# A change to a kernel

A Trainium2 kernel in Tile. Each change is traced through the code before it is run; then its result is given, and at the end why.

## The inputs

From the reference program:

~~~python
D_MODEL = 2048
BATCH = 1
SEQ = 512
DEPTH = 1
CHUNK = 64
QUERY_BLOCK = 128
D_MIX = D_MODEL
SB_WIDTH = D_MIX // 2
SB_HEADS = 8
SB_HEAD_DIM = SB_WIDTH // SB_HEADS
GLA_VALUE_WIDTH = D_MIX - SB_WIDTH
GLA_HEADS = 4
GLA_KEY_WIDTH = GLA_VALUE_WIDTH // 2
GLA_HEAD_K = GLA_KEY_WIDTH // GLA_HEADS
GLA_HEAD_V = GLA_VALUE_WIDTH // GLA_HEADS
GLA_GATE_RANK = 16
GLA_GATE_TAU = 16.0
NORM_EPS = 1e-6
SPLIT_SIZES = (SB_WIDTH, SB_WIDTH, SB_WIDTH, SB_WIDTH,
               GLA_KEY_WIDTH, GLA_KEY_WIDTH, GLA_VALUE_WIDTH,
               GLA_VALUE_WIDTH, GLA_GATE_RANK)
IN_WIDTH = sum(SPLIT_SIZES)
kernel_name = "hybrid_stickbreaking_gla_block"
_drawn_inputs = setup_inputs
def setup_inputs(seed: int = 0) -> dict:
    key = jax.random.key(seed)
    ks = jax.random.split(key, 11)
    f32 = jnp.float32
    x = jax.random.normal(ks[0], (BATCH, SEQ, D_MODEL), f32)
    norm_gain = 1.0 + 0.02 * jax.random.normal(ks[1], (DEPTH, D_MODEL), f32)
    w_in = jax.random.normal(ks[2], (DEPTH, D_MODEL, IN_WIDTH), f32) * D_MODEL ** -0.5
    sb_q_gain = 1.0 + 0.02 * jax.random.normal(ks[3], (DEPTH, SB_HEAD_DIM), f32)
    sb_k_gain = 1.0 + 0.02 * jax.random.normal(ks[4], (DEPTH, SB_HEAD_DIM), f32)
    sb_o_gain = 1.0 + 0.02 * jax.random.normal(ks[5], (DEPTH, SB_WIDTH), f32)
    gla_w_alpha = jax.random.normal(ks[6], (DEPTH, GLA_GATE_RANK, GLA_KEY_WIDTH), f32) * GLA_GATE_RANK ** -0.5
    gla_b_alpha = 0.1 * jax.random.normal(ks[7], (DEPTH, GLA_KEY_WIDTH), f32)
    gla_o_gain = 1.0 + 0.02 * jax.random.normal(ks[8], (DEPTH, GLA_VALUE_WIDTH), f32)
    w_out = jax.random.normal(ks[9], (DEPTH, D_MIX, D_MODEL), f32) * (0.5 * D_MIX ** -0.5)
    return {"x": x, "norm_gain": norm_gain, "w_in": w_in, "sb_q_gain": sb_q_gain,
            "sb_k_gain": sb_k_gain, "sb_o_gain": sb_o_gain, "gla_w_alpha": gla_w_alpha,
            "gla_b_alpha": gla_b_alpha, "gla_o_gain": gla_o_gain, "w_out": w_out}
def setup_inputs(seed=0):
    import zlib
    import numpy as np
    out = dict(_drawn_inputs(seed))
    spreads = {}
    factors = {'norm_gain': 5.157,
     'sb_q_gain': 8.0,
     'sb_k_gain': 8.0,
     'sb_o_gain': 8.0,
     'gla_b_alpha': 6.373,
     'gla_o_gain': 8.0}
    for name, (base, spread) in spreads.items():
        noise = np.random.default_rng([zlib.crc32(name.encode()), seed]).standard_normal(out[name].shape)
        drawn = base * np.exp(spread * noise) if base else spread * noise
        out[name] = __import__('jax').numpy.asarray(drawn.astype(out[name].dtype))
    for name, factor in factors.items():
        out[name] = (out[name] * factor).astype(out[name].dtype)
    return out
~~~

## The kernel

This version passes the check below. Lines that stand in the diff are not repeated here, as marked.

~~~python
from contextlib import ExitStack
import concourse.bass as bass
import concourse.tile as tile
from concourse import mybir
from concourse._compat import with_exitstack
F32 = mybir.dt.float32
F32R = mybir.dt.float32r
AF = mybir.ActivationFunctionType
ALU = mybir.AluOpType
PSUM = bass.MemoryType.PSUM
P = 128
S = 512
D = 2048
NK = D // P
NB = S // P
KU = 2
NU = NK // KU
NG_IN = 14
NG_OUT = 4
SBH = 8
GH = 4
RANK = 16
EPS = 1e-6
# ... lines 24 to 35 stand in the diff
    work = ctx.enter_context(tc.tile_pool(name="work", bufs=1))
    small = ctx.enter_context(tc.tile_pool(name="small", bufs=1))
# ... lines 38 to 49 stand in the diff
        return small.tile([P, n], F32, name=name, tag=f"sm{n}", bufs=16)
    def urgent():
        return tc.high_priority(offset=URGENT)
    turn = [0]
    def evac(dst, src, scale=None):
        turn[0] ^= 1
        if turn[0]:
            if scale is None:
                nc.scalar.copy(dst, src)
            else:
                nc.scalar.activation(dst, src, AF.Copy, scale=scale)
        elif scale is None:
            nc.vector.tensor_copy(dst, src)
        else:
            nc.vector.tensor_scalar(dst, src, scale, None, ALU.mult)
    def blocked(ap, n=NB):
        return ap.rearrange("p (b c) -> p b c", b=n)
    def spread(ap, n, c):
        return ap.rearrange("p (b o) -> p b o", o=1).broadcast_to([P, n, c])
    def weight_unit(src, tag):
        with urgent():
            st = wpool.tile([P, KU, S], F32, name=f"st_{tag}", tag="st", bufs=2)
            nc.sync.dma_start(st, src)
            hi = wpool.tile([P, KU, S], F32R, name=f"hi_{tag}", tag="hi", bufs=3)
            nc.scalar.copy(hi, st)
# ... lines 75 to 83 stand in the diff
                    k = u * KU + i
                    js = slice(j * P, (j + 1) * P)
                    first, last = k == 0, k == NK - 1
                    if tmajor:
                        terms = [(a_hi[k][:, js], hi[:, i, :]), (a_hi[k][:, js], lo[:, i, :]),
                                 (a_lo[k][:, js], hi[:, i, :])]
                    else:
# ... lines 91 to 124 stand in the diff
        nc.scalar.activation(y, y, AF.Exp, scale=-0.5)
        t = sm(f"t_{tag}", n)
        nc.vector.tensor_tensor(t, y, y, ALU.mult)
        nc.vector.scalar_tensor_tensor(t, t, -0.5, v, ALU.mult, ALU.mult)
        r = sm(f"r_{tag}", n)
        nc.vector.scalar_tensor_tensor(r, t, 1.5, y, ALU.add, ALU.mult)
        return r
    def rstd_of(ss, n, d, tag):
# ... lines 133 to 252 stand in the diff
                nc.vector.tensor_scalar(t, kvs[b], gm[h][:, b:b + 1], None, ALU.mult)
            else:
# ... lines 255 to 260 stand in the diff
            o = ptile(f"o{h}_{half}")
            for c in range(2):
# ... lines 263 to 271 stand in the diff
                b = half * 2 + c
# ... lines 273 to 299 stand in the diff
            with urgent():
                evac(t, acc[j])
            for h in range(4):
                junk = work.tile([P, P], F32, name=f"jq_{tag}{j}{h}", tag="junkq", bufs=1)
                nc.scalar.activation(junk, t[:, h * P:(h + 1) * P], AF.Square,
                                     accum_out=ss[:, j * 4 + h:j * 4 + h + 1])
            ns.append(t)
        v = sm(f"v_{tag}", 16)
        nc.vector.tensor_tensor(blocked(v), blocked(ss), spread(rstd2, NB, 4), ALU.mult)
        nc.vector.tensor_scalar(v, v, EPS, None, ALU.add)
        r = rsqrt(v, 16, tag)
# ... lines 311 to 325 stand in the diff
        nc.vector.tensor_tensor(lo, t, hi.bitcast(F32), ALU.subtract)
        return hi, lo, t
# ... lines 328 to 340 stand in the diff
        nc.scalar.activation(e, e, AF.Ln, bias=1.0)
        sp = e
        nc.vector.scalar_tensor_tensor(sp, ps, 0.0, e, ALU.max, ALU.add)
        for d in diag:
            ds = slice(d * P, (d + 1) * P)
            nc.gpsimd.affine_select(out=sp[:, ds], in_=sp[:, ds], compare_op=ALU.is_gt, fill=0.0,
                                    base=0, pattern=[[-1, P]], channel_multiplier=1)
        cs = wk(f"cs_{tag}")
        nc.vector.tensor_tensor_scan(cs[:, ::-1], rst[:, ::-1], sp[:, ::-1], 0.0, ALU.mult, ALU.add)
        nc.vector.tensor_tensor(cs, ps, cs, ALU.subtract)
        for d in diag:
            ds = slice(d * P, (d + 1) * P)
# ... lines 353 to 373 stand in the diff
            junk = work.tile([P, P], F32, name=f"ja{h}{tb}", tag="junkq", bufs=1)
# ... lines 375 to 413 stand in the diff
        for j in range(4):
            et = e0 + j
            z = wk(f"gz{et}")
            with urgent():
                nc.vector.tensor_tensor(z, acc[j], rbc, ALU.mult)
            e = wk(f"ge{et}")
            nc.scalar.activation(e, z, AF.Abs)
            nc.scalar.activation(e, e, AF.Exp, scale=-1.0)
            nc.scalar.activation(e, e, AF.Ln, bias=1.0)
# ... lines 423 to 445 stand in the diff
    t = w.reshape(NK, P, n, S)
    if order is not None:
        t = t[order]
    t = t.reshape(NU, KU, P, n, S).transpose(3, 0, 2, 1, 4)
    return np.ascontiguousarray(t)
def kernel(x, norm_gain, w_in, sb_q_gain, sb_k_gain, sb_o_gain, gla_w_alpha,
           gla_b_alpha, gla_o_gain, w_out):
    import numpy as np
    import concourse.bacc as bacc
    from concourse.bass_utils import run_bass_kernel_spmd
    a = np.asarray
    w = a(w_in)[0]
    rows = [a(norm_gain)[0].reshape(16, P), a(sb_q_gain)[0].reshape(1, P), a(sb_k_gain)[0].reshape(1, P),
            a(sb_o_gain)[0].reshape(8, P), a(gla_b_alpha)[0].reshape(4, P), a(gla_o_gain)[0].reshape(8, P)]
    arrays = {
        "x": np.ascontiguousarray(a(x)[0]),
        "xT": np.ascontiguousarray(a(x)[0].T),
        "w_in": _tiled(w[:, :NG_IN * S]),
        "w_lr": np.ascontiguousarray(w[:, NG_IN * S:].reshape(NK, P, RANK).transpose(1, 0, 2)),
        "w_alpha": np.ascontiguousarray(a(gla_w_alpha)[0]),
        "vecs": np.ascontiguousarray(np.concatenate(rows, 0).T),
        "w_out": _tiled(a(w_out)[0], list(range(8, 16)) + list(range(8))),
    }
    nc = bacc.Bacc("TRN2", target_bir_lowering=False, num_devices=1)
    args = [nc.dram_tensor(f"in_{k}", v.shape, mybir.dt.from_np(v.dtype), kind="ExternalInput").ap()
            for k, v in arrays.items()]
    o = nc.dram_tensor("out_0", (S, D), F32, kind="ExternalOutput").ap()
    with tile.TileContext(nc) as tc:
        body(tc, *args, o)
    r = run_bass_kernel_spmd(nc, [{f"in_{k}": v for k, v in arrays.items()}], core_ids=[0])
    return r.results[0]["out_0"].reshape(1, S, D)
~~~

## The check

Each version is built for the chip and then run in the instruction-level simulator with its race detector on. The run must end, and the outputs must be finite and agree with the reference within bounds. A version can fail by a data race, a semaphore race, a deadlock, NaN or inf, wrong values, a read of memory that it has not written, or a refusal by the build. The simulator fills memory that was never written with NaN and refuses most reads of bytes that still belong to an earlier tile. Tile gives a tile its slot at its first write; tiles of one tag take their slots in the order in which the code first writes them, while other ready work may be reordered; a deadlock over slots is found when the kernel is built.

## Change 1, to the kernel above

~~~diff
--- before.py
+++ after.py
@@ -24,12 +24,40 @@
 INV_TAU = 1.0 / 16.0
 HD_SCALE = float(P) ** -0.5
 V_NG, V_GQ, V_GK, V_GO, V_BA, V_GGO, NV = 0, 16, 17, 18, 26, 30, 38
-NWK, NRING = 10, 26
+NWK, NWT, NRING = 8, 6, 26
 URGENT = 1500
+LAT_W = 12.0
+class Sides:
+    def __init__(self):
+        self.t = 0.0
+        self.chains = []
+    def spawn(self, gen):
+        c = [gen, None, self.t]
+        self.chains.append(c)
+        self.advance(c)
+    def advance(self, c):
+        try:
+            y = next(c[0])
+        except StopIteration:
+            self.chains.remove(c)
+            return
+        c[1], c[2] = (y, self.t) if callable(y) else (None, self.t + y)
+    def step(self):
+        for c in self.chains:
+            if c[2] <= self.t and (c[1] is None or c[1]()):
+                self.advance(c)
+                return
+    def until(self, cond):
+        while not cond():
+            t = self.t
+            self.step()
+            if self.t == t:
+                self.t += 0.5
+    def idle(self):
+        return not self.chains
 @with_exitstack
 def body(ctx: ExitStack, tc: tile.TileContext, x, xT, w_in, w_lr, w_alpha, vecs, w_out, out):
     nc = tc.nc
-    nc.scalar.preload_act_table_set("natural_log_exp_and_others")
     const = ctx.enter_context(tc.tile_pool(name="const", bufs=1))
     hpool = ctx.enter_context(tc.tile_pool(name="hpool", bufs=1))
     wpool = ctx.enter_context(tc.tile_pool(name="wpool", bufs=1))
@@ -38,12 +66,29 @@
     ring = ctx.enter_context(tc.tile_pool(name="ring", bufs=1))
     pacc = ctx.enter_context(tc.tile_pool(name="pacc", bufs=4, space=PSUM))
     pside = ctx.enter_context(tc.tile_pool(name="pside", bufs=4, space=PSUM))
+    ctx.enter_context(tc.manual_schedule(engines={mybir.EngineType.PE}))
+    side = Sides()
+    def mm(o, l, r, **kw):
+        n = r.free_size()
+        slow = 4.0 if l.dtype == F32 or n < 256 else 1.0
+        side.t += n * slow * 0.422e-3
+        nc.tensor.matmul(o, l, r, **kw)
+    def transpose(o, i):
+        side.t += 0.109
+        nc.tensor.transpose(o, i, ident)
     def ptile(name):
         return pside.tile([P, S], F32, name=name, tag="side")
     def wk(name, dt=F32):
         return work.tile([P, S], dt, name=name, tag="wk", bufs=NWK)
+    held = [0]
     def rt(name, dt=F32):
+        held[0] += 1
+        assert held[0] <= NRING, name
         return ring.tile([P, S], dt, name=name, tag="ring", bufs=NRING)
+    def drop(n):
+        held[0] -= n
+    def room(n):
+        return lambda: held[0] + n <= NRING
     def spl(name):
         return work.tile([P, S], F32R, name=name, tag="spl", bufs=8)
     def sm(name, n):
@@ -75,9 +120,11 @@
             lo = wpool.tile([P, KU, S], F32R, name=f"lo_{tag}", tag="lo", bufs=3)
             nc.vector.tensor_tensor(lo, st, hi.bitcast(F32), ALU.subtract)
         return hi, lo
-    def product(src, a_hi, a_lo, tmajor, tag):
+    def product(src, a_hi, a_lo, tmajor, tag, before=None):
         acc = [pacc.tile([P, S], F32, name=f"acc_{tag}_{j}", tag="acc") for j in range(4)]
         for u in range(NU):
+            if before is not None:
+                before(u)
             hi, lo = weight_unit(src[u], f"{tag}_{u}")
             for j in range(4):
                 for i in range(KU):
@@ -91,34 +138,36 @@
                         terms = [(hi[:, i, js], a_hi[k]), (hi[:, i, js], a_lo[k]),
                                  (lo[:, i, js], a_hi[k])]
                     for n, (l, r) in enumerate(terms):
-                        nc.tensor.matmul(acc[j], l, r, start=first and n == 0, stop=last and n == 2)
+                        mm(acc[j], l, r, start=first and n == 0, stop=last and n == 2)
+                if u < NU - 1 or j == 3:
+                    side.step()
         return acc
+    with urgent():
+        nc.scalar.preload_act_table_set("natural_log_exp_and_others")
     vec = const.tile([P, NV], F32, name="vec")
-    nc.scalar.dma_start(vec, vecs)
+    with urgent():
+        nc.scalar.dma_start(vec, vecs)
     h_hi = [hpool.tile([P, S], F32R, name=f"h_hi{k}") for k in range(NK)]
     h_lo = [hpool.tile([P, S], F32R, name=f"h_lo{k}") for k in range(NK)]
-    with urgent():
-        for k in range(NK):
-            xk = rt(f"xk{k}")
-            nc.scalar.dma_start(xk, xT[k * P:(k + 1) * P, :])
-            g = vec[:, V_NG + k:V_NG + k + 1]
-            nc.scalar.activation(h_hi[k], xk, AF.Copy, scale=g)
-            nc.vector.scalar_tensor_tensor(h_lo[k], xk, g, h_hi[k].bitcast(F32), ALU.mult, ALU.subtract)
+    def load_h(u):
+        with urgent():
+            for k in range(u * KU, (u + 1) * KU):
+                xk = ring.tile([P, S], F32, name=f"xk{k}", tag="ring", bufs=NRING)
+                nc.sync.dma_start(xk, xT[k * P:(k + 1) * P, :])
+                g = vec[:, V_NG + k:V_NG + k + 1]
+                nc.scalar.activation(h_hi[k], xk, AF.Copy, scale=g)
+                nc.vector.scalar_tensor_tensor(h_lo[k], xk, g, h_hi[k].bitcast(F32), ALU.mult, ALU.subtract)
     ident = const.tile([P, P], F32, name="ident")
     nc.gpsimd.memset(ident, 1.0)
     nc.gpsimd.affine_select(out=ident, in_=ident, compare_op=ALU.is_equal, fill=0.0,
                             base=0, pattern=[[-1, P]], channel_multiplier=1)
-    ones = const.tile([P, S], F32, name="ones")
-    nc.gpsimd.memset(ones, 1.0)
-    blk = const.tile([P, S], F32, name="blk")
-    nc.gpsimd.memset(blk, 1.0)
-    nc.gpsimd.memset(blocked(blk)[:, :, 0:1], 0.0)
-    rstB = const.tile([P, S], F32, name="rstB")
-    nc.gpsimd.memset(rstB, 1.0)
-    nc.gpsimd.memset(rstB[:, 383:384], 0.0)
-    rstC = const.tile([P, S], F32, name="rstC")
-    nc.gpsimd.memset(rstC, 1.0)
-    nc.gpsimd.memset(rstC[:, 255:256], 0.0)
+    runs = const.tile([P, 2 * S], F32, name="runs")
+    nc.gpsimd.memset(runs, 1.0)
+    nc.gpsimd.memset(runs[:, S - 1:S], 0.0)
+    whole = runs[:, S:2 * S]
+    rstB = runs[:, P:P + S]
+    rstC = runs[:, 2 * P:2 * P + S]
+    ones = runs[:, S:S + P]
     def rsqrt(v, n, tag):
         y = sm(f"y_{tag}", n)
         nc.scalar.activation(y, v, AF.Ln)
@@ -133,120 +182,143 @@
         v = sm(f"v_{tag}", n)
         nc.vector.tensor_scalar(v, ss, 1.0 / d, EPS, ALU.mult, ALU.add)
         return rsqrt(v, n, tag)
-    ss16 = sm("ssx", 16)
-    for j in range(NB):
-        for i in range(4):
-            xt = rt(f"xt{j}_{i}")
-            nc.gpsimd.dma_start(xt, x[j * P:(j + 1) * P, i * S:(i + 1) * S])
-            nc.scalar.activation(xt, xt, AF.Square, accum_out=ss16[:, j * 4 + i:j * 4 + i + 1])
-    ss4 = sm("ssx4", NB)
-    nc.vector.tensor_reduce(ss4, blocked(ss16), mybir.AxisListType.X, ALU.add)
     rstd = const.tile([P, NB], F32, name="rstd")
-    nc.vector.tensor_copy(rstd, rstd_of(ss4, NB, D, "x"))
     rstd2 = const.tile([P, NB], F32, name="rstd2")
-    nc.vector.scalar_tensor_tensor(rstd2, rstd, 1.0 / P, rstd, ALU.mult, ALU.mult)
     rbc = const.tile([P, S], F32, name="rbc")
-    ps = ptile("rbc_ps")
-    for j in range(NB):
-        dg = work.tile([P, P], F32, name=f"dg{j}", tag="dg", bufs=2)
-        nc.vector.tensor_scalar(dg, ident, rstd[:, j:j + 1], None, ALU.mult)
-        nc.tensor.matmul(ps[:, j * P:(j + 1) * P], ones[:, 0:P], dg, start=True, stop=True)
-    nc.vector.tensor_copy(rbc, ps)
-    def by_token(src, tag):
-        acc = product(src, h_hi, h_lo, True, tag)
+    gqs = const.tile([P, 1], F32, name="gqs")
+    gk = vec[:, V_GK:V_GK + 1]
+    def x_norm():
+        ss16 = sm("ssx", 16)
+        for j in range(NB):
+            for i in range(4):
+                xt = wk(f"xt{j}_{i}")
+                nc.sync.dma_start(xt, x[j * P:(j + 1) * P, i * S:(i + 1) * S])
+                nc.scalar.activation(xt, xt, AF.Square, accum_out=ss16[:, j * 4 + i:j * 4 + i + 1])
+        ss4 = sm("ssx4", NB)
+        nc.vector.tensor_reduce(ss4, blocked(ss16), mybir.AxisListType.X, ALU.add)
+        nc.vector.tensor_copy(rstd, rstd_of(ss4, NB, D, "x"))
+        nc.vector.scalar_tensor_tensor(rstd2, rstd, 1.0 / P, rstd, ALU.mult, ALU.mult)
+        nc.vector.tensor_scalar(gqs, vec[:, V_GQ:V_GQ + 1], HD_SCALE, None, ALU.mult)
+        dgs = []
+        for j in range(NB):
+            dg = work.tile([P, P], F32, name=f"dg{j}", tag="dg", bufs=2)
+            nc.vector.tensor_scalar(dg, ident, rstd[:, j:j + 1], None, ALU.mult)
+            dgs.append(dg)
+            if j % 2:
+                yield 22.0 if j == 1 else 1.0
+                if j == 1:
+                    ps = ptile("rbc_ps")
+                for jj in (j - 1, j):
+                    mm(ps[:, jj * P:(jj + 1) * P], ones, dgs[jj], start=True, stop=True)
+        nc.vector.tensor_copy(rbc, ps)
+        done.add("rbc")
+    done = set()
+    qe, ke, gm = [], [], []
+    def decays():
+        lr_st = wk("lr_st")
+        nc.sync.dma_start(lr_st[:, 0:NK * RANK], w_lr)
+        wa = rt("wa")
+        nc.gpsimd.memset(wa, 0.0)
+        nc.sync.dma_start(wa[0:RANK, :], w_alpha)
+        nc.sync.dma_start(wa[RANK:2 * RANK, :], w_alpha)
+        blk = rt("blk")
+        nc.gpsimd.memset(blk, 1.0)
+        nc.gpsimd.memset(blocked(blk)[:, :, 0:1], 0.0)
+        lws = []
+        for q in range(4):
+            lw = spl(f"lr_w{q}")
+            nc.gpsimd.memset(lw.bitcast(F32), 0.0)
+            lw4 = blocked(lw)
+            src = lr_st[:, q * 4 * RANK:(q + 1) * 4 * RANK].rearrange("p (k r) -> p k r", k=4)
+            nc.scalar.copy(lw4[:, :, 0:RANK], src)
+            nc.vector.tensor_tensor(lw4[:, :, RANK:2 * RANK], src, lw4[:, :, 0:RANK].bitcast(F32), ALU.subtract)
+            lws.append(lw)
+        yield 8.0
+        yield lambda: "rbc" in done
+        ps = ptile("lr_ps")
+        for k in range(NK):
+            w = lws[k // 4][:, (k % 4) * P:(k % 4 + 1) * P]
+            mm(ps, w, h_hi[k], start=k == 0, stop=False)
+            mm(ps, w, h_lo[k], start=False, stop=k == NK - 1)
+            if k % 4 == 3 and k < NK - 1:
+                yield 0.0
+        lrT = wk("lrT")
+        nc.vector.tensor_tensor(lrT, ps, rbc, ALU.mult)
+        yield 2.5
+        for h in range(GH):
+            ps = ptile(f"lg{h}")
+            mm(ps, wa[:, h * P:(h + 1) * P], lrT, start=True, stop=True)
+            lg = wk(f"lgs{h}")
+            nc.scalar.activation(lg, ps, AF.Identity, bias=vec[:, V_BA + h:V_BA + h + 1])
+            e = wk(f"lge{h}")
+            nc.scalar.activation(e, lg, AF.Abs)
+            nc.scalar.activation(e, e, AF.Exp, scale=-1.0)
+            nc.scalar.activation(e, e, AF.Ln, bias=1.0)
+            nc.vector.scalar_tensor_tensor(lg, lg, 0.0, e, ALU.min, ALU.subtract)
+            cum = e
+            nc.vector.tensor_tensor_scan(cum, blk, lg, 0.0, ALU.mult, ALU.add)
+            mid = blocked(cum)[:, :, 63:64]
+            am = sm(f"amid{h}", NB)
+            nc.scalar.activation(am.rearrange("p (b o) -> p b o", o=1), mid, AF.Exp, scale=INV_TAU)
+            cp = lg
+            nc.vector.tensor_tensor(blocked(cp), blocked(cum), mid.broadcast_to([P, NB, P]), ALU.subtract)
+            qe_h, ke_h = rt(f"qe{h}"), rt(f"ke{h}")
+            nc.scalar.activation(qe_h, cp, AF.Exp, scale=INV_TAU)
+            nc.scalar.activation(ke_h, cp, AF.Exp, scale=-INV_TAU)
+            g = sm(f"gm{h}", 3)
+            nc.vector.tensor_tensor(g.rearrange("p (b o) -> p b o", o=1), blocked(qe_h)[:, 0:3, P - 1:P],
+                                    am[:, 1:4].rearrange("p (b o) -> p b o", o=1), ALU.mult)
+            nc.vector.scalar_tensor_tensor(qe_h, qe_h, HD_SCALE, rbc, ALU.mult, ALU.mult)
+            nc.vector.tensor_tensor(ke_h, ke_h, rbc, ALU.mult)
+            qe.append(qe_h), ke.append(ke_h), gm.append(g)
+            if h == GH - 1:
+                drop(2)
+            if h < GH - 1:
+                yield 3.0
+        done.add("decays")
+    def by_token(src, tag, before=None):
+        acc = product(src, h_hi, h_lo, True, tag, before)
         v = []
+        side.until(room(NB))
         for j in range(NB):
             t = rt(f"{tag}_{j}")
             with urgent():
                 evac(t, acc[j], rstd[:, j:j + 1])
             v.append(t)
         return v
-    gv = [by_token(w_in[10], "gv0")]
-    lr_st = wk("lr_st")
-    nc.scalar.dma_start(lr_st[:, 0:NK * RANK], w_lr)
-    wa = rt("wa")
-    nc.gpsimd.memset(wa, 0.0)
-    nc.scalar.dma_start(wa[0:RANK, :], w_alpha)
-    nc.scalar.dma_start(wa[RANK:2 * RANK, :], w_alpha)
-    ps = ptile("lr_ps")
-    for q in range(4):
-        lw = wk(f"lr_w{q}", F32R)
-        nc.gpsimd.memset(lw.bitcast(F32), 0.0)
-        lw4 = blocked(lw)
-        src = lr_st[:, q * 4 * RANK:(q + 1) * 4 * RANK].rearrange("p (k r) -> p k r", k=4)
-        nc.scalar.copy(lw4[:, :, 0:RANK], src)
-        nc.vector.tensor_tensor(lw4[:, :, RANK:2 * RANK], src, lw4[:, :, 0:RANK].bitcast(F32), ALU.subtract)
-        for i in range(4):
-            k = q * 4 + i
-            nc.tensor.matmul(ps, lw[:, i * P:(i + 1) * P], h_hi[k], start=k == 0, stop=False)
-            nc.tensor.matmul(ps, lw[:, i * P:(i + 1) * P], h_lo[k], start=False, stop=k == NK - 1)
-    lrT = wk("lrT")
-    nc.vector.tensor_tensor(lrT, ps, rbc, ALU.mult)
-    qe, ke, gm = [], [], []
-    for h in range(GH):
-        ps = ptile(f"lg{h}")
-        nc.tensor.matmul(ps, wa[:, h * P:(h + 1) * P], lrT, start=True, stop=True)
-        lg = wk(f"lgs{h}")
-        nc.scalar.activation(lg, ps, AF.Identity, bias=vec[:, V_BA + h:V_BA + h + 1])
-        e = wk(f"lge{h}")
-        nc.scalar.activation(e, lg, AF.Abs)
-        nc.scalar.activation(e, e, AF.Exp, scale=-1.0)
-        nc.scalar.activation(e, e, AF.Ln, bias=1.0)
-        nc.vector.scalar_tensor_tensor(lg, lg, 0.0, e, ALU.min, ALU.subtract)
-        cum = e
-        nc.vector.tensor_tensor_scan(cum, blk, lg, 0.0, ALU.mult, ALU.add)
-        mid = blocked(cum)[:, :, 63:64]
-        am = sm(f"amid{h}", NB)
-        nc.scalar.activation(am.rearrange("p (b o) -> p b o", o=1), mid, AF.Exp, scale=INV_TAU)
-        cp = lg
-        nc.vector.tensor_tensor(blocked(cp), blocked(cum), mid.broadcast_to([P, NB, P]), ALU.subtract)
-        qe_h, ke_h = rt(f"qe{h}"), rt(f"ke{h}")
-        nc.scalar.activation(qe_h, cp, AF.Exp, scale=INV_TAU)
-        nc.scalar.activation(ke_h, cp, AF.Exp, scale=-INV_TAU)
-        g = sm(f"gm{h}", 3)
-        nc.vector.tensor_tensor(g.rearrange("p (b o) -> p b o", o=1), blocked(qe_h)[:, 0:3, P - 1:P],
-                                am[:, 1:4].rearrange("p (b o) -> p b o", o=1), ALU.mult)
-        nc.vector.scalar_tensor_tensor(qe_h, qe_h, HD_SCALE, rbc, ALU.mult, ALU.mult)
-        nc.vector.tensor_tensor(ke_h, ke_h, rbc, ALU.mult)
-        qe.append(qe_h), ke.append(ke_h), gm.append(g)
-    gv.append(by_token(w_in[11], "gv1"))
-    onT = [None] * 16
     def decayed(src, f, tag):
         acc = product(src, h_hi, h_lo, False, tag)
         r = []
+        side.until(room(1))
         for h in range(GH):
             t = rt(f"{tag}d{h}")
             with urgent():
                 nc.vector.tensor_tensor(t, acc[h], f[h], ALU.mult)
+            drop(1)
             r.append(t)
         return r
-    ki = decayed(w_in[9], ke, "gk")
-    kin = []
-    for h in range(GH):
+    onT = [None] * 16
+    def gla_keys(h, kin):
+        yield 3.0
+        yield room(1)
         ps = ptile(f"kt{h}")
         for b in range(NB - 1):
             bs = slice(b * P, (b + 1) * P)
-            nc.tensor.transpose(ps[:, bs], ki[h][:, bs], ident)
+            transpose(ps[:, bs], ki[h][:, bs])
         t = rt(f"kin{h}")
         nc.vector.tensor_copy(t[:, :3 * P], ps[:, :3 * P])
-        kin.append(t)
-    qd = decayed(w_in[8], qe, "gq")
+        kin[h] = t
     def gla_head(h):
         v = gv[h // 2]
         vs = slice((h % 2) * 256, (h % 2) * 256 + 256)
-        ps = ptile(f"sc{h}")
-        for b in range(NB):
-            bs = slice(b * P, (b + 1) * P)
-            nc.tensor.matmul(ps[:, bs], ki[h][:, bs], qd[h][:, bs], start=True, stop=True)
-        sc = wk(f"scT{h}")
-        nc.scalar.copy(sc, ps)
-        nc.gpsimd.affine_select(out=blocked(sc), in_=blocked(sc), compare_op=ALU.is_ge, fill=0.0,
-                                base=0, pattern=[[0, NB], [1, P]], channel_multiplier=-1)
-        m = [None]
+        yield 3.0
+        yield lambda: h < 2 or onT[8 + 2 * (h - 2)] is not None
         kv0, kv1 = ptile(f"kv{h}_0"), ptile(f"kv{h}_1")
         kvs = [kv0[:, 0:256], kv0[:, 256:512], kv1[:, 0:256]]
         for b in range(3):
-            nc.tensor.matmul(kvs[b], kin[h][:, b * P:(b + 1) * P], v[b][:, vs], start=True, stop=True)
+            mm(kvs[b], kin[h][:, b * P:(b + 1) * P], v[b][:, vs], start=True, stop=True)
+        drop(1)
+        m = [None]
         for b in range(3):
             t = work.tile([P, 256], F32, name=f"m{h}_{b}", tag="mst", bufs=4)
             if b == 0:
@@ -255,6 +327,17 @@
                 nc.vector.tensor_tensor(t, kvs[b], m[b], ALU.add)
                 nc.vector.tensor_scalar(t, t, gm[h][:, b:b + 1], None, ALU.mult)
             m.append(t)
+        yield 0.0
+        ps = ptile(f"sc{h}")
+        for b in range(NB):
+            bs = slice(b * P, (b + 1) * P)
+            mm(ps[:, bs], ki[h][:, bs], qd[h][:, bs], start=True, stop=True)
+        drop(1)
+        sc = wk(f"scT{h}")
+        nc.scalar.copy(sc, ps)
+        nc.gpsimd.affine_select(out=blocked(sc), in_=blocked(sc), compare_op=ALU.is_ge, fill=0.0,
+                                base=0, pattern=[[0, NB], [1, P]], channel_multiplier=-1)
+        yield 6.0
         ss = sm(f"sso{h}", NB)
         on = []
         for half in range(2):
@@ -263,9 +346,9 @@
                 b = half * 2 + c
                 bs = slice(b * P, (b + 1) * P)
                 oc = o[:, c * 256:(c + 1) * 256]
-                nc.tensor.matmul(oc, sc[:, bs], v[b][:, vs], start=True, stop=b == 0)
+                mm(oc, sc[:, bs], v[b][:, vs], start=True, stop=b == 0)
                 if b > 0:
-                    nc.tensor.matmul(oc, qd[h][:, bs], m[b], start=False, stop=True)
+                    mm(oc, qd[h][:, bs], m[b], start=False, stop=True)
             t = wk(f"on{h}_{half}")
             evac(t, o)
             for c in range(2):
@@ -273,27 +356,28 @@
                 junk = work.tile([P, 256], F32, name=f"jo{h}_{b}", tag="junk", bufs=1)
                 nc.scalar.activation(junk, t[:, c * 256:(c + 1) * 256], AF.Square, accum_out=ss[:, b:b + 1])
             on.append(t)
+            if half == 0:
+                yield 0.0
+        drop(5 if h % 2 else 1)
         r = rstd_of(ss, NB, 256, f"o{h}")
         for half in range(2):
             nc.vector.tensor_tensor(blocked(on[half], 2), blocked(on[half], 2),
                                     spread(r[:, half * 2:half * 2 + 2], 2, 256), ALU.mult)
+        yield 10.0
+        yield room(2)
         for e in range(2):
             ps = ptile(f"ot{h}_{e}")
             for b in range(NB):
-                nc.tensor.transpose(ps[:, b * P:(b + 1) * P],
-                                    on[b // 2][:, (b % 2) * 256 + e * P:(b % 2) * 256 + (e + 1) * P], ident)
+                transpose(ps[:, b * P:(b + 1) * P],
+                          on[b // 2][:, (b % 2) * 256 + e * P:(b % 2) * 256 + (e + 1) * P])
             t = rt(f"gonT{h}_{e}")
             et = h * 2 + e
             evac(t, ps, vec[:, V_GGO + et:V_GGO + et + 1])
             onT[8 + et] = t
-    for h in range(GH):
-        gla_head(h)
-    gqs = const.tile([P, 1], F32, name="gqs")
-    nc.vector.tensor_scalar(gqs, vec[:, V_GQ:V_GQ + 1], HD_SCALE, None, ALU.mult)
-    gk = vec[:, V_GK:V_GK + 1]
-    def qk_normed(src, gain, tag):
+    def normed(src, gain, tag, ts):
         acc = product(src, h_hi, h_lo, True, tag)
         ns = []
+        side.until(room(NB))
         ss = sm(f"ss_{tag}", 16)
         for j in range(NB):
             t = rt(f"n_{tag}{j}")
@@ -311,15 +395,19 @@
         nc.vector.tensor_tensor(blocked(r), blocked(r), spread(rstd, NB, 4), ALU.mult)
         for j in range(NB):
             nc.vector.tensor_tensor(blocked(ns[j]), blocked(ns[j]), spread(r[:, j * 4:j * 4 + 4], 4, P), ALU.mult)
-        ts = []
-        for h in range(4):
-            ps = ptile(f"T_{tag}{h}")
-            for j in range(NB):
-                nc.tensor.transpose(ps[:, j * P:(j + 1) * P], ns[j][:, h * P:(h + 1) * P], ident)
-            t = rt(f"t_{tag}{h}")
-            evac(t, ps, gain)
-            ts.append(t)
-        return ts
+        def turned():
+            yield 16.0
+            for h in range(4):
+                yield room(1)
+                ps = ptile(f"T_{tag}{h}")
+                for j in range(NB):
+                    transpose(ps[:, j * P:(j + 1) * P], ns[j][:, h * P:(h + 1) * P])
+                t = rt(f"t_{tag}{h}")
+                evac(t, ps, gain)
+                ts.append(t)
+                yield 0.0
+            drop(4)
+        side.spawn(turned())
     def split(t, tag):
         hi, lo = spl(f"hi_{tag}"), spl(f"lo_{tag}")
         nc.vector.tensor_copy(hi, t)
@@ -328,13 +416,13 @@
     def scores(ps, q, k, tb):
         (qh, ql, qf), (kh, kl, kf) = q, k
         if tb == 0:
-            nc.tensor.matmul(ps, qf[:, 0:P], kf[:, 0:P], start=True, stop=True)
+            mm(ps, qf[:, 0:P], kf[:, 0:P], start=True, stop=True)
             return
         ts, n = slice(tb * P, (tb + 1) * P), (tb + 1) * P
-        nc.tensor.matmul(ps, qh[:, ts], kh[:, :n], start=True, stop=False)
-        nc.tensor.matmul(ps, qh[:, ts], kl[:, :n], start=False, stop=False)
-        nc.tensor.matmul(ps, ql[:, ts], kh[:, :n], start=False, stop=True)
-    def weights(ps, diag, rst, tag):
+        mm(ps, qh[:, ts], kh[:, :n], start=True, stop=False)
+        mm(ps, qh[:, ts], kl[:, :n], start=False, stop=False)
+        mm(ps, ql[:, ts], kh[:, :n], start=False, stop=True)
+    def weights(ps, diag, rst, tag, w):
         e = wk(f"e_{tag}")
         nc.scalar.activation(e, ps, AF.Abs)
         nc.scalar.activation(e, e, AF.Exp, scale=-1.0)
@@ -353,21 +441,67 @@
             nc.gpsimd.affine_select(out=cs[:, ds], in_=cs[:, ds], compare_op=ALU.is_gt, fill=-1e30,
                                     base=0, pattern=[[-1, P]], channel_multiplier=1)
         nc.scalar.activation(cs, cs, AF.Exp)
+        yield LAT_W
         pt = ptile(f"wT_{tag}")
         for b in range(4):
             bs = slice(b * P, (b + 1) * P)
-            nc.tensor.transpose(pt[:, bs], cs[:, bs], ident)
-        w = wk(f"w_{tag}")
+            transpose(pt[:, bs], cs[:, bs])
         evac(w, pt)
-        return w
-    def head_out(h, wts, v):
+    live = [0, 0]
+    def attention(g, qT, kT, v):
+        yield lambda: len(kT) == 4 and len(qT) == 4 and len(v) == 4
+        def bank(ps, diag, rst, tag, ready):
+            live[0] += 1
+            live[1] += 1
+            w = work.tile([P, S], F32, name=f"w_{tag}", tag="wT", bufs=NWT)
+            yield from weights(ps, diag, rst, tag, w)
+            live[0] -= 1
+            ready.append(w)
+        def blocks(w, lo, n):
+            return [w[:, (lo + i) * P:(lo + i + 1) * P] for i in range(n)]
+        def outs(h, n, c, ab):
+            yield lambda: len(c) == 1 and len(ab) == 2
+            yield 2.5
+            wts = [blocks(ab[1], 3, 1), blocks(c[0], 2 * n, 2), blocks(ab[1], 0, 3), blocks(ab[0], 0, 4)]
+            yield from head_out(h, wts, v, 2 + n)
+        free = lambda: live[0] < 3 and live[1] < NWT
+        for hp in range(2):
+            qk = []
+            for n in range(2):
+                h = 2 * hp + n
+                qk.append((split(qT[h], f"q{g}{h}"), split(kT[h], f"k{g}{h}")))
+            yield 4.0
+            yield free
+            ps = ptile(f"zC{g}{hp}")
+            for n in range(2):
+                scores(ps[:, n * 256:(n + 1) * 256], *qk[n], 1)
+            c = []
+            side.spawn(bank(ps, [1, 3], rstC, f"C{g}{hp}", c))
+            for n in range(2):
+                t = f"{g}{hp}{n}"
+                ab = []
+                yield free
+                ps = ptile(f"zA{t}")
+                scores(ps, *qk[n], 3)
+                side.spawn(bank(ps, [3], whole, f"A{t}", ab))
+                yield free
+                ps = ptile(f"zB{t}")
+                scores(ps[:, 0:384], *qk[n], 2)
+                scores(ps[:, 384:512], *qk[n], 0)
+                drop(2)
+                side.spawn(bank(ps, [2, 3], rstB, f"B{t}", ab))
+                side.spawn(outs(4 * g + 2 * hp + n, n, c, ab))
+    def head_out(h, wts, v, frees):
         hs = slice((h % 4) * P, (h % 4 + 1) * P)
         ps = ptile(f"a{h}")
         ss = sm(f"ssa{h}", 4)
         for tb in range(NB):
             ts = slice(tb * P, (tb + 1) * P)
             for sb in range(tb + 1):
-                nc.tensor.matmul(ps[:, ts], wts[tb][sb], v[sb][:, hs], start=sb == 0, stop=sb == tb)
+                mm(ps[:, ts], wts[tb][sb], v[sb][:, hs], start=sb == 0, stop=sb == tb)
+        live[1] -= frees
+        if h % 4 == 3:
+            drop(4)
         an = wk(f"an{h}")
         evac(an, ps)
         for tb in range(NB):
@@ -375,39 +509,36 @@
             nc.scalar.activation(junk, an[:, tb * P:(tb + 1) * P], AF.Square, accum_out=ss[:, tb:tb + 1])
         r = rstd_of(ss, 4, P, f"a{h}")
         nc.vector.tensor_tensor(blocked(an), blocked(an), spread(r, NB, P), ALU.mult)
+        yield 9.0
+        yield room(1)
         pt = ptile(f"aT{h}")
         for tb in range(NB):
             ts = slice(tb * P, (tb + 1) * P)
-            nc.tensor.transpose(pt[:, ts], an[:, ts], ident)
+            transpose(pt[:, ts], an[:, ts])
         t = rt(f"aonT{h}")
         evac(t, pt, vec[:, V_GO + h:V_GO + h + 1])
         onT[h] = t
-    def blocks(w, lo, n):
-        return [w[:, (lo + i) * P:(lo + i + 1) * P] for i in range(n)]
+    def start(u):
+        load_h(u)
+        if u == 2:
+            side.spawn(x_norm())
+        elif u == 4:
+            side.spawn(decays())
+    gv = [by_token(w_in[10], "gv0", start)]
+    gv.append(by_token(w_in[11], "gv1"))
+    ki = decayed(w_in[9], ke, "gk")
+    kin = [None] * GH
+    for h in range(GH):
+        side.spawn(gla_keys(h, kin))
+    qd = decayed(w_in[8], qe, "gq")
+    for h in range(GH):
+        side.spawn(gla_head(h))
     for g in range(2):
-        qT = qk_normed(w_in[0 + g], gqs, f"q{g}")
-        kT = qk_normed(w_in[2 + g], gk, f"k{g}")
-        v = by_token(w_in[4 + g], f"sv{g}")
-        for hp in range(2):
-            hh = (2 * hp, 2 * hp + 1)
-            wts = [[None] * 4, [None] * 4]
-            psc = ptile(f"zC{g}{hp}")
-            for n in range(2):
-                t = f"{g}{hp}{n}"
-                q, k = split(qT[hh[n]], f"q{t}"), split(kT[hh[n]], f"k{t}")
-                ps = ptile(f"zA{t}")
-                scores(ps, q, k, 3)
-                wts[n][3] = blocks(weights(ps, [3], ones, f"A{t}"), 0, 4)
-                ps = ptile(f"zB{t}")
-                scores(ps[:, 0:384], q, k, 2)
-                scores(ps[:, 384:512], q, k, 0)
-                w = weights(ps, [2, 3], rstB, f"B{t}")
-                wts[n][2], wts[n][0] = blocks(w, 0, 3), blocks(w, 3, 1)
-                scores(psc[:, n * 256:(n + 1) * 256], q, k, 1)
-            w = weights(psc, [1, 3], rstC, f"C{g}{hp}")
-            wts[0][1], wts[1][1] = blocks(w, 0, 2), blocks(w, 2, 2)
-            for n in range(2):
-                head_out(4 * g + 2 * hp + n, wts[n], v)
+        qT, kT, v = [], [], []
+        normed(w_in[0 + g], gqs, f"q{g}", qT)
+        normed(w_in[2 + g], gk, f"k{g}", kT)
+        side.spawn(attention(g, qT, kT, v))
+        v.extend(by_token(w_in[4 + g], f"sv{g}"))
     m_hi, m_lo = [None] * 16, [None] * 16
     for gi, e0 in ((12, 8), (13, 12), (6, 0), (7, 4)):
         acc = product(w_in[gi], h_hi, h_lo, False, f"g{gi}")
@@ -423,23 +554,31 @@
             nc.vector.scalar_tensor_tensor(e, z, 0.0, e, ALU.min, ALU.subtract)
             nc.scalar.activation(e, e, AF.Exp)
             nc.vector.tensor_tensor(e, z, e, ALU.mult)
+            assert onT[et] is not None, et
             nc.vector.tensor_tensor(e, e, onT[et], ALU.mult)
+            drop(1)
             hi = rt(f"mh{et}", F32R)
             lo = rt(f"ml{et}", F32R) if et >= 8 else spl(f"ml{et}")
             nc.scalar.copy(hi, e)
             nc.vector.tensor_tensor(lo, e, hi.bitcast(F32), ALU.subtract)
             m_hi[et], m_lo[et] = hi, lo
+    assert side.idle()
     order = [8, 9, 10, 11, 12, 13, 14, 15, 0, 1, 2, 3, 4, 5, 6, 7]
     mh, ml = [m_hi[i] for i in order], [m_lo[i] for i in order]
     for g in range(NG_OUT):
         cs = slice(g * S, (g + 1) * S)
-        acc = product(w_out[g], mh, ml, True, f"o{g}")
+        xr = []
+        def residual(u):
+            if 2 <= u < 2 + NB:
+                j = u - 2
+                t = wk(f"xr{g}_{j}")
+                tc.keep_in_program_order(nc.sync.dma_start(t, x[j * P:(j + 1) * P, cs]))
+                xr.append(t)
+        acc = product(w_out[g], mh, ml, True, f"o{g}", residual)
         for j in range(NB):
-            xr = wk(f"xr{g}_{j}")
-            nc.scalar.dma_start(xr, x[j * P:(j + 1) * P, cs])
             with urgent():
-                nc.vector.tensor_tensor(xr, acc[j], xr, ALU.add)
-            nc.sync.dma_start(out[j * P:(j + 1) * P, cs], xr)
+                nc.vector.tensor_tensor(xr[j], acc[j], xr[j], ALU.add)
+            nc.scalar.dma_start(out[j * P:(j + 1) * P, cs], xr[j])
 def _tiled(w, order=None):
     import numpy as np
     n = w.shape[1] // S
~~~

### Trace

1. Hunks in order.
- `NWK` 10→8, `NWT` 6 added; class `Sides`; the preload moves.
- `manual_schedule` for PE, wrappers `mm` and `transpose`, ring counter `held` with `drop` and `room`.
- `product` gains `before` and calls `side.step()`.
- `load_h` replaces the up-front h load; xk keeps tag ring but is not counted.
- `runs` replaces ones, rstB and rstC; blk becomes a ring tile.
- `x_norm`, `decays`, `gla_keys`, `gla_head`, `turned`, `weights`, `attention`, `bank`, `outs` and `head_out` become generators. Tag wT is added, and lr_w moves from wk to spl.
- The residual is prefetched into wk during the output product; output DMAs move to scalar.

2. Do the views of `runs` carry the right zeros? Only element 511 is 0. `rstB = runs[:, 128:640]` has its zero at 383, `rstC = runs[:, 256:768]` at 255, `whole` is 512..1023 and all 1, and `ones` is 512..639. These equal the old masks. Nothing writes `runs` later.

3. SBUF in bytes per partition.
- h 32×2048 = 65536; st, hi, lo 8×4096 = 32768; ring 26×2048 = 53248.
- wk 16384, wT 12288, spl 16384.
- junkq 512, junk 1024, mst 4096, dg 1024. Running sum 203264.
- const: vec 160, ident 512, runs 4096, rbc 2048, three small ones 96, giving 6912. Sum 210176.
- small: sm16 1024, sm4 and sm3 at most 512 each when padded to 32 bytes. Sum 212224.

The Trainium skill's SBUF page puts usable space at about 208 KiB. About 600 bytes remain, so it fits. PSUM is 4+4 banks.

4. Is anything read before its writer has been traced? `x_norm` is spawned at u=2 and runs to its first yield at j==1, so rstd, rstd2 and gqs are traced before `by_token` reads `rstd[:, j:j+1]`. The rbc copy precedes `done.add("rbc")`, and `decays` waits on that. `start(u)` calls `load_h(u)` before unit u's matmuls. lr_ps reads all sixteen h tiles, so is k=15 loaded by then? The rbc matmul comes 22 µs after u=2. One unit is 24 matmuls × 0.216 = 5.2 side units at `slow` 1, so u=2 is near t=10.4 and rbc lands near t=32 to 34, at u=6. lr_ps k=0..3 needs u≤1, and each `yield 0.0` group is taken one step later.

5. That needs closer arithmetic, because h_hi[15] is written only in `load_h(7)`. NU = 8, so one product is 8 units × 24 × 0.216 = 41.5. After the first pair there is one more `yield 1.0`, with the second pair at about t=34. The lr_ps groups follow at successive steps: the wait on "rbc" clears at a step near t=35, inside u=6 (31.1..36.3), with k=0..3 issued there. A step comes every 6 matmuls, 1.3 units. k=4..7 lands near 36.5, k=8..11 near 38, and k=12..15 near 39, after `before(7)` at about 36.3. The first pair cannot come before 10.4+22 = 32.4. Even if every group fell 1.3 after the previous one from 33.7, k=12..15 would be at about 39, when u=7 is loaded; its predecessor k=8..11 needs only u=5. The order holds.

6. Are ke and qe ready? `decays` then yields 2.5 and three times 3.0, about 15 units, ending in gv1 (41.5..83). `decayed(…, ke)` reads f[h] after the gk product near t=124. kin is produced during gq (from 124), before the gla heads start near 166. Closed.

7. Ring count: gv0 4; wa and blk 2; qe, ke 8 (14), `drop(2)` gives 12; gv1 16; gk and gq swap one for one; kin 20. Heads 0..3 drop 3, 7, 3, 7 and add 2 each: 8 remain. q0 and k0 end at 16 with a peak of 20, v0 20; attention removes 8+4 and adds 4: 12. Group 1 peaks at 24 and ends at 16. Gates for et≥8 add 1 each: 24. All are ≤26. The xk tiles are uncounted, but their readers are ACT and DVE, traced beside them, while held is at most 14 or so.

8. The mst tag has 4 slots and each gla head writes 3; do two interleaved heads lock? Head 0 issues kv0 and sc0, then yields 6.0; head 1 issues kv1 and sc1. m1_0 takes the fourth slot; m1_1 must wait for m0_0, read in head 0's o at b=1, which comes later on PE. Of the side work, PE issues only sc1 and o0 half 0 before that. kv1_0 and kv1_1 stay in two side banks, sc0 is evacuated by ACT, sc1 likewise, so o0 half 0 obtains a bank. It reads m0_0 and frees it; half 1 frees m0_1 and m0_2. With strict rotation o0 half 1 would take kv1_0's bank, which needs m1_1, already freed by half 0. No cycle. Head 2 waits for `onT[8]`, by when head 1's o is traced.

9. wk with 8 slots. Two gla heads hold sc, on, on each: 6, with normed using no wk. In attention `live[0] < 3` limits cs to 2 before a new bank's e and cs: 4, plus at most 4 an tiles: 8. Output: xr 4 per g, with g+1's 4 beside them; g+2 reuses slots after g's out DMAs, traced earlier.

10. wT: `live[1] < NWT` precedes each bank, and heads free 2 and 3, matching A,B and A,B,C. `ab[0]` is A because A is spawned earlier with the same LAT_W. spl: 8 per hp, and the next splits follow the scores that read them; in the gates ml takes 8 after attention. dg: two, read before the next two.

11. PSUM side tiles: each ps is evacuated in the segment that fills it, except rbc_ps and lr_ps; lr_ps follows rbc_ps. The open lr_ps group owns its bank, so another tile's first_mm cannot clear its bits.

12. Trace-time asserts: `onT[et]` for et 8..15 is ready long before; et 4..7 have about four products, 165 units, after attention 1 starts, against a chain of under 100. `side.idle()` then holds. The semantics of `free_size` and `keep_in_program_order` are not stated by the Trainium skill, and no printed line shows misuse.

13. Weighing: no fault was found. The riskiest access is the interleaved m tiles on four mst slots, closed by `mm(oc, qd[h][:, bs], m[b], …)` of head 0 preceding any PE need for m1_1. Forecast: the version is expected to pass; a slot deadlock is the main remaining risk.

Verdict before the run: it passes the check (chance of passing: 82 in 100).

### Result

The version passed the check.

## Why change 1 passed

A near version read memory that it had not written, or went out of bounds:

~~~text
RuntimeError: Attempt to read data for sbuf tensor vec_82 (id: 6) accessed memory that's uninitialized
~~~

From that version to this one:

~~~diff
--- before.py
+++ after.py
@@ -146,4 +146,6 @@
         nc.scalar.preload_act_table_set("natural_log_exp_and_others")
     vec = const.tile([P, NV], F32, name="vec")
+    with urgent():
+        nc.scalar.dma_start(vec, vecs)
     h_hi = [hpool.tile([P, S], F32R, name=f"h_hi{k}") for k in range(NK)]
     h_lo = [hpool.tile([P, S], F32R, name=f"h_lo{k}") for k in range(NK)]
@@ -153,6 +155,4 @@
                 xk = ring.tile([P, S], F32, name=f"xk{k}", tag="ring", bufs=NRING)
                 nc.sync.dma_start(xk, xT[k * P:(k + 1) * P, :])
-                if k == 0:
-                    nc.scalar.dma_start(vec, vecs)
                 g = vec[:, V_NG + k:V_NG + k + 1]
                 nc.scalar.activation(h_hi[k], xk, AF.Copy, scale=g)
@@ -206,5 +206,5 @@
             dgs.append(dg)
             if j % 2:
-                yield 30.0 if j == 1 else 1.0
+                yield 22.0 if j == 1 else 1.0
                 if j == 1:
                     ps = ptile("rbc_ps")
@@ -234,5 +234,5 @@
             nc.vector.tensor_tensor(lw4[:, :, RANK:2 * RANK], src, lw4[:, :, 0:RANK].bitcast(F32), ALU.subtract)
             lws.append(lw)
-        yield 40.0
+        yield 8.0
         yield lambda: "rbc" in done
         ps = ptile("lr_ps")
@@ -519,7 +519,11 @@
         evac(t, pt, vec[:, V_GO + h:V_GO + h + 1])
         onT[h] = t
-    side.spawn(x_norm())
-    side.spawn(decays())
-    gv = [by_token(w_in[10], "gv0", load_h)]
+    def start(u):
+        load_h(u)
+        if u == 2:
+            side.spawn(x_norm())
+        elif u == 4:
+            side.spawn(decays())
+    gv = [by_token(w_in[10], "gv0", start)]
     gv.append(by_token(w_in[11], "gv1"))
     ki = decayed(w_in[9], ke, "gk")
~~~

Tile orders a read after a write only if the write is traced first. The place that could most easily have broken is `vec`. `Sides.spawn` calls `self.advance(c)` at once, so `x_norm` is traced up to its first yield at the spawn, and that stretch holds `nc.vector.tensor_scalar(gqs, vec[:, V_GQ:V_GQ + 1], HD_SCALE, None, ALU.mult)`. Here `nc.scalar.dma_start(vec, vecs)` stands right after the tile, ahead of every reader, and `start` spawns `x_norm` only at `u == 2`.

The near version issued that DMA inside `load_h` under `if k == 0:`, while `side.spawn(x_norm())` came before `by_token(w_in[10], "gv0", load_h)`. The `gqs` read was therefore traced before any write of `vec`. The message names `vec_82` but no instruction; by the printed code the `gqs` line is the only read of `vec` traced before that DMA, since `decays` does not touch `vec` before its first yields and `load_h` reads it only after the DMA.

`urgent()` did not supply the protection: it changes priority, while the position in the code creates the dependency. The kernel before the change loaded `vec` straight after its tile too. The rule comes from the message and the printed code. Whether restoring the DMA's place alone would cure the near version was not run.

On a chip. No chip run of this version is shown, and a pass in the simulator leaves that open.

The trace in hindsight. The forecast was right, but step 4, the deciding step, asked about `rstd`, `gqs` and the h tiles and never about `vec`, which the near version broke; step 13 ranked the mst slots riskiest instead.

Step 5 is false: "A step comes every 6 matmuls" and "k=12..15 near 39". With `if u < NU - 1 or j == 3`, unit 7 has a single step, at j = 3. By recount k=0..3 and k=4..7 fall in u=6, k=8..11 at the end of u=7, and k=12..15 in gv1. The order still holds, with more margin.

Step 7 adds the gates after attention has ended, a guess about timing; the pass settles that the `rt` assert held. It also settles the slot and space doubts. Step 12 left the builder's calls open.

To carry over. When work moves into generators that run to their first yield at the spawn, list every tile which that first stretch reads, constants included, and check that each tile's load is traced before it is read there.
